# Output-projection stage: placement of the two-row tail load of the FFN output weights, and a one-block skew of the transpose and h-block work on PE, ACT and DVE

A Trainium2 kernel in raw Bass, reviewed for correctness before it was run.

## The reference

~~~python
import math
import jax
import jax.numpy as jnp
from jax import lax
import numpy as np
D_MODEL = 1024
BATCH = 1
SEQ = 512
DEPTH = 2
N_MIXERS = 2
GDN_HEADS = 8
GDN_DK = 128
GDN_DV = 128
GDN_CONV = 4
GDN_CHUNK = 64
GDN_IN = 2 * GDN_HEADS * GDN_DK + 2 * GDN_HEADS * GDN_DV + 2 * GDN_HEADS
DSA_HEADS = 16
DSA_QK_DIM = 64
DSA_V_DIM = 64
DSA_Q_LORA = 256
DSA_KV_LORA = 256
IDX_HEADS = 8
IDX_DIM = 64
TOPK_MAX = 256
Q_BLOCK = 128
DSA_IN = DSA_Q_LORA + DSA_KV_LORA + IDX_DIM + IDX_HEADS
FFN_HIDDEN = -(-8 * D_MODEL // (3 * 256)) * 256
NORM_EPS = 1e-6
L2_EPS = 1e-6
kernel_name = "hybrid_gdn_dsa_sandwich_adaln_trunk"
def rms_norm(x, g):
    xf = x.astype(jnp.float32)
    y = xf * lax.rsqrt(jnp.mean(xf * xf, axis=-1, keepdims=True) + NORM_EPS)
    return y.astype(x.dtype) * g
def layer_norm(x, g, b):
    xf = x.astype(jnp.float32)
    mu = jnp.mean(xf, axis=-1, keepdims=True)
    var = jnp.mean(jnp.square(xf - mu), axis=-1, keepdims=True)
    return ((xf - mu) * lax.rsqrt(var + NORM_EPS)).astype(x.dtype) * g + b
def l2_normalize(x):
    return x * lax.rsqrt(jnp.sum(x * x, axis=-1, keepdims=True) + L2_EPS)
def causal_dwconv(u, w):
    K, C = w.shape
    return lax.conv_general_dilated(
        u.astype(jnp.float32), w.astype(jnp.float32)[:, None, :],
        window_strides=(1,), padding=[(K - 1, 0)],
        dimension_numbers=('NWC', 'WIO', 'NWC'), feature_group_count=C)
def chunk_gated_delta_rule(q, k, v, g, beta):
    B, S, H, DK = q.shape
    DV = v.shape[-1]
    C = GDN_CHUNK
    N = S // C
    def chunks(t):
        t = t.reshape(B, N, C, H, *t.shape[3:])
        return jnp.moveaxis(t, (1, 3), (0, 2))
    q, k, v, g, beta = chunks(q), chunks(k), chunks(v), chunks(g), chunks(beta)
    G = jnp.cumsum(g, axis=-1)
    pos = jnp.arange(C)
    lower = pos[:, None] >= pos[None, :]
    strict = pos[:, None] > pos[None, :]
    decay = jnp.exp(jnp.where(lower, G[..., :, None] - G[..., None, :], -jnp.inf))
    kb = k * beta[..., None]
    L = jnp.where(strict, jnp.einsum('nbhid,nbhjd->nbhij', kb, k) * decay, 0.0)
    A = L + jnp.eye(C, dtype=L.dtype)
    u = lax.linalg.triangular_solve(A, v * beta[..., None], left_side=True, lower=True)
    w = lax.linalg.triangular_solve(A, kb * jnp.exp(G)[..., None], left_side=True, lower=True)
    attn = jnp.einsum('nbhid,nbhjd->nbhij', q, k) * decay
    g_last = G[..., -1]
    q_g = q * jnp.exp(G)[..., None]
    k_g = k * jnp.exp(g_last[..., None] - G)[..., None]
    def step(state, xs):
        u_c, w_c, qg_c, kg_c, attn_c, gl_c = xs
        v_new = u_c - jnp.einsum('bhck,bhkv->bhcv', w_c, state)
        o_c = (jnp.einsum('bhck,bhkv->bhcv', qg_c, state)
               + jnp.einsum('bhij,bhjv->bhiv', attn_c, v_new))
        state = (state * jnp.exp(gl_c)[..., None, None]
                 + jnp.einsum('bhck,bhcv->bhkv', kg_c, v_new))
        return state, o_c
    state0 = jnp.zeros((B, H, DK, DV), jnp.float32)
    _, o = lax.scan(step, state0, (u, w, q_g, k_g, attn, g_last))
    return jnp.moveaxis(o, (0, 2), (1, 3)).reshape(B, S, H, DV)
def gdn_mixer(h, w_in, conv_w, a_log, dt_bias, norm_g, w_out):
    B, S, _ = h.shape
    H = GDN_HEADS
    HK = GDN_HEADS * GDN_DK
    HV = GDN_HEADS * GDN_DV
    proj = h @ w_in
    qkv, z, b_raw, a_raw = jnp.split(proj, [2 * HK + HV, 2 * HK + 2 * HV, 2 * HK + 2 * HV + H], axis=-1)
    qkv = jax.nn.silu(causal_dwconv(qkv, conv_w))
    q, k, v = jnp.split(qkv, [HK, 2 * HK], axis=-1)
    q = l2_normalize(q.reshape(B, S, H, GDN_DK)) * (GDN_DK ** -0.5)
    k = l2_normalize(k.reshape(B, S, H, GDN_DK))
    v = v.reshape(B, S, H, GDN_DV)
    beta = jax.nn.sigmoid(b_raw.astype(jnp.float32))
    g = -jnp.exp(a_log.astype(jnp.float32)) * jax.nn.softplus(
        a_raw.astype(jnp.float32) + dt_bias.astype(jnp.float32))
    o = chunk_gated_delta_rule(q, k, v, g, beta)
    o = rms_norm(o, norm_g) * jax.nn.silu(z.reshape(B, S, H, GDN_DV).astype(jnp.float32))
    return o.reshape(B, S, HV).astype(h.dtype) @ w_out
def dsa_mixer(h, w_in, q_norm_g, kv_norm_g, w_uq, w_uk, w_uv, w_qidx, kidx_ln_g, kidx_ln_b, w_out):
    B, S, _ = h.shape
    topk = min(TOPK_MAX, S // 4)
    proj = h @ w_in
    c_q, c_kv, k_idx, w_idx = jnp.split(
        proj, [DSA_Q_LORA, DSA_Q_LORA + DSA_KV_LORA, DSA_Q_LORA + DSA_KV_LORA + IDX_DIM], axis=-1)
    c_q = rms_norm(c_q, q_norm_g)
    c_kv = rms_norm(c_kv, kv_norm_g)
    q = (c_q @ w_uq).reshape(B, S, DSA_HEADS, DSA_QK_DIM)
    q_idx = (c_q @ w_qidx).reshape(B, S, IDX_HEADS, IDX_DIM)
    k_idx = layer_norm(k_idx, kidx_ln_g, kidx_ln_b)
    w_idx = w_idx * ((IDX_HEADS ** -0.5) * (IDX_DIM ** -0.5))
    nb = S // Q_BLOCK
    def blocks(t):
        return jnp.swapaxes(t.reshape(B, nb, Q_BLOCK, *t.shape[2:]), 0, 1)
    starts = jnp.arange(nb, dtype=jnp.int32) * Q_BLOCK
    key_pos = jnp.arange(S, dtype=jnp.int32)
    def attend_block(args):
        q_b, qi_b, wi_b, t0 = args
        t = t0 + jnp.arange(Q_BLOCK, dtype=jnp.int32)
        logits = jnp.einsum('bqhd,bsd->bqhs', qi_b, k_idx).astype(jnp.float32)
        score = jnp.einsum('bqh,bqhs->bqs', wi_b.astype(jnp.float32), jax.nn.relu(logits))
        score = jnp.where(key_pos[None, None, :] <= t[None, :, None], score, -jnp.inf)
        _, idx = lax.top_k(score, topk)
        valid = idx <= t[None, :, None]
        kv_sel = jax.vmap(lambda kv, i: kv[i])(c_kv, idx)
        q_lat = jnp.einsum('bqhd,hdc->bqhc', q_b, w_uk)
        s = jnp.einsum('bqhc,bqkc->bqhk', q_lat, kv_sel).astype(jnp.float32) * (DSA_QK_DIM ** -0.5)
        s = jnp.where(valid[:, :, None, :], s, -jnp.inf)
        p = jax.nn.softmax(s, axis=-1).astype(kv_sel.dtype)
        o_lat = jnp.einsum('bqhk,bqkc->bqhc', p, kv_sel)
        o = jnp.einsum('bqhc,hcv->bqhv', o_lat, w_uv)
        return o.reshape(B, Q_BLOCK, DSA_HEADS * DSA_V_DIM)
    o = lax.map(attend_block, (blocks(q), blocks(q_idx), blocks(w_idx), starts))
    o = jnp.swapaxes(o, 0, 1).reshape(B, S, DSA_HEADS * DSA_V_DIM)
    return o @ w_out
def swiglu(h, w_in, w_out):
    gate, up = jnp.split(h @ w_in, 2, axis=-1)
    return (jax.nn.silu(gate) * up) @ w_out
def _normal(key, shape, fan_in, gain=1.0):
    return jax.random.normal(key, shape, jnp.float32) * (gain * fan_in ** -0.5)
def setup_inputs(seed: int = 0) -> dict:
    key = jax.random.key(seed)
    ks = jax.random.split(key, 23)
    D = D_MODEL
    n_gdn = (DEPTH + N_MIXERS - 1) // N_MIXERS
    n_dsa = DEPTH // N_MIXERS
    HK = GDN_HEADS * GDN_DK
    HV = GDN_HEADS * GDN_DV
    nrm = lambda k, s: jax.random.normal(k, s, jnp.float32)
    x = nrm(ks[0], (BATCH, SEQ, D))
    c = nrm(ks[1], (BATCH, D))
    ada_w = _normal(ks[2], (DEPTH, D, 6 * D), D, 0.5)
    ada_b = 0.02 * nrm(ks[3], (DEPTH, 6 * D))
    norm_g = 1.0 + 0.05 * nrm(ks[4], (DEPTH, 4, D))
    ffn_w_in = _normal(ks[5], (DEPTH, D, 2 * FFN_HIDDEN), D)
    ffn_w_out = _normal(ks[6], (DEPTH, FFN_HIDDEN, D), FFN_HIDDEN)
    gdn_w_in = _normal(ks[7], (n_gdn, D, GDN_IN), D)
    gdn_conv_w = _normal(ks[8], (n_gdn, GDN_CONV, 2 * HK + HV), GDN_CONV)
    gdn_a_log = jnp.log(jax.random.uniform(ks[9], (n_gdn, GDN_HEADS), jnp.float32, 1.0, 16.0))
    dt = jnp.exp(jax.random.uniform(ks[10], (n_gdn, GDN_HEADS), jnp.float32,
                                    math.log(1e-3), math.log(1e-1)))
    gdn_dt_bias = dt + jnp.log(-jnp.expm1(-dt))
    gdn_norm_g = 1.0 + 0.05 * nrm(ks[11], (n_gdn, GDN_DV))
    gdn_w_out = _normal(ks[12], (n_gdn, HV, D), HV)
    dsa_w_in = _normal(ks[13], (n_dsa, D, DSA_IN), D)
    dsa_q_norm_g = 1.0 + 0.05 * nrm(ks[14], (n_dsa, DSA_Q_LORA))
    dsa_kv_norm_g = 1.0 + 0.05 * nrm(ks[15], (n_dsa, DSA_KV_LORA))
    dsa_w_uq = _normal(ks[16], (n_dsa, DSA_Q_LORA, DSA_HEADS * DSA_QK_DIM), DSA_Q_LORA)
    dsa_w_uk = _normal(ks[17], (n_dsa, DSA_HEADS, DSA_QK_DIM, DSA_KV_LORA), DSA_KV_LORA)
    dsa_w_uv = _normal(ks[18], (n_dsa, DSA_HEADS, DSA_KV_LORA, DSA_V_DIM), DSA_KV_LORA)
    dsa_w_qidx = _normal(ks[19], (n_dsa, DSA_Q_LORA, IDX_HEADS * IDX_DIM), DSA_Q_LORA)
    dsa_kidx_ln_g = 1.0 + 0.05 * nrm(ks[20], (n_dsa, IDX_DIM))
    dsa_kidx_ln_b = 0.02 * nrm(ks[21], (n_dsa, IDX_DIM))
    dsa_w_out = _normal(ks[22], (n_dsa, DSA_HEADS * DSA_V_DIM, D), DSA_HEADS * DSA_V_DIM)
    return {"x": x, "c": c, "ada_w": ada_w, "ada_b": ada_b, "norm_g": norm_g,
            "ffn_w_in": ffn_w_in, "ffn_w_out": ffn_w_out,
            "gdn_w_in": gdn_w_in, "gdn_conv_w": gdn_conv_w, "gdn_a_log": gdn_a_log,
            "gdn_dt_bias": gdn_dt_bias, "gdn_norm_g": gdn_norm_g, "gdn_w_out": gdn_w_out,
            "dsa_w_in": dsa_w_in, "dsa_q_norm_g": dsa_q_norm_g, "dsa_kv_norm_g": dsa_kv_norm_g,
            "dsa_w_uq": dsa_w_uq, "dsa_w_uk": dsa_w_uk, "dsa_w_uv": dsa_w_uv,
            "dsa_w_qidx": dsa_w_qidx, "dsa_kidx_ln_g": dsa_kidx_ln_g,
            "dsa_kidx_ln_b": dsa_kidx_ln_b, "dsa_w_out": dsa_w_out}
def reference(x, c, ada_w, ada_b, norm_g, ffn_w_in, ffn_w_out,
              gdn_w_in, gdn_conv_w, gdn_a_log, gdn_dt_bias, gdn_norm_g, gdn_w_out,
              dsa_w_in, dsa_q_norm_g, dsa_kv_norm_g, dsa_w_uq, dsa_w_uk, dsa_w_uv,
              dsa_w_qidx, dsa_kidx_ln_g, dsa_kidx_ln_b, dsa_w_out):
    c_act = jax.nn.silu(c)
    for layer in range(DEPTH):
        mod = c_act @ ada_w[layer] + ada_b[layer]
        sh_m, sc_m, ga_m, sh_f, sc_f, ga_f = [m[:, None, :] for m in jnp.split(mod, 6, axis=-1)]
        h = rms_norm(x, norm_g[layer, 0]) * (1.0 + sc_m) + sh_m
        j = layer // N_MIXERS
        if layer % N_MIXERS == 0:
            y = gdn_mixer(h, gdn_w_in[j], gdn_conv_w[j], gdn_a_log[j], gdn_dt_bias[j],
                          gdn_norm_g[j], gdn_w_out[j])
        else:
            y = dsa_mixer(h, dsa_w_in[j], dsa_q_norm_g[j], dsa_kv_norm_g[j], dsa_w_uq[j],
                          dsa_w_uk[j], dsa_w_uv[j], dsa_w_qidx[j], dsa_kidx_ln_g[j],
                          dsa_kidx_ln_b[j], dsa_w_out[j])
        x = x + (1.0 + ga_m) * rms_norm(y, norm_g[layer, 1])
        h = rms_norm(x, norm_g[layer, 2]) * (1.0 + sc_f) + sh_f
        y = swiglu(h, ffn_w_in[layer], ffn_w_out[layer])
        x = x + (1.0 + ga_f) * rms_norm(y, norm_g[layer, 3])
    return x
_drawn_inputs = setup_inputs
def setup_inputs(seed=0):
    import zlib
    import numpy as np
    out = dict(_drawn_inputs(seed))
    spreads = {}
    factors = {'dsa_kidx_ln_b': 3.846}
    for name, (base, spread) in spreads.items():
        noise = np.random.default_rng([zlib.crc32(name.encode()), seed]).standard_normal(out[name].shape)
        drawn = base * np.exp(spread * noise) if base else spread * noise
        out[name] = jnp.asarray(drawn.astype(out[name].dtype))
    for name, factor in factors.items():
        out[name] = (out[name] * factor).astype(out[name].dtype)
    return out
~~~

## The kernel before

This version passed the check below.

Parts that the change does not touch are left out, as marked.

~~~python
from contextlib import ExitStack
import concourse.bass as bass
from concourse import mybir
F32 = mybir.dt.float32
F32R = mybir.dt.float32r
ALU = mybir.AluOpType
ACT = mybir.ActivationFunctionType
AX_X = mybir.AxisListType.X
P = 128
BIG = 1.0e30
TAKEN = -3.0e38
EPS = 1e-6
class Chain:
    def __init__(self, eng, sem):
        self.eng, self.sem, self.n, self.turns = eng, sem, 0, None
    def inc(self, ins):
        ins.then_inc(self.sem, 1)
        self.n += 1
    def wait(self):
        self.eng.wait_ge(self.sem, self.n if self.turns is None else self.turns + self.n)
    def __call__(self, ins):
        self.inc(ins)
# ... lines 23 to 47 left out
def build_trunk(nc, x, c, ada_w, ada_b, norm_g, ffn_w_in, ffn_w_out,
# ... lines 49 to 51 left out
    _, S, D = x.shape
    DC = D // P
    NB = S // P
    FC = ffn_w_out.shape[1] // P
    H = gdn_a_log.shape[1]
    CONV = gdn_conv_w.shape[1]
    QKV = gdn_conv_w.shape[2] // P
    HG = 4
    NG = H // HG
    AH, DH, LAT = dsa_w_uk.shape[1:]
    LC = LAT // P
    IH = dsa_w_qidx.shape[2] // DH
    SMALL = DH + IH
    TOPK = min(256, S // 4)
    PARTS = [8, 8, 6]
    assert S == 512 and D == 1024 and H == 8 and QKV == 24 and sum(PARTS) == FC
    assert LAT == 256 and DH == 64 and AH == 16 and IH == 8 and TOPK == P
    Q_GDN_IN = 0
    N_GDN_IN = (QKV + H) // 4
    Q_GDN_OUT = Q_GDN_IN + N_GDN_IN
    Q_FFN = [Q_GDN_OUT + 2, 0]
    N_FFN = sum(p // 2 + 2 for p in PARTS)
    Q_DSA = Q_FFN[0] + N_FFN
    Q_DSA_OUT = Q_DSA + 3
    Q_FFN[1] = Q_DSA_OUT + 2
    with ExitStack() as ctx:
# ... lines 78 to 106 left out
        VEC = DC + 8 * DC + 1 + 2 * LC
# ... lines 108 to 114 left out
        coef = fixed("coef", [P, 2, 4, DC])
        raw = [fixed(f"raw{i}", [P, 8, 256]) for i in range(2)]
        w_hi = fixed("w_hi", [P, 4, 1024], F32R)
        w_lo = fixed("w_lo", [P, 4, 1024], F32R)
# ... lines 119 to 189 left out
        ckv_lo = dsa("ckv_lo", [P, LC, S], F32R)
        q_at = dsa.at
        q_t = dsa("q_t", [P, 8, S])
        k_at = dsa.at
# ... lines 194 to 203 left out
        rsum = dsa("rsum", [P, 2, 8])
        latent = fixed("latent", [P, 2, LC, S], at=q_at)
        sq_lat = fixed("sq_lat", [P, 2, LC, S], at=k_at)
        o_t_hi = fixed("o_t_hi", [P, 8, S], F32R, at=q_at)
        o_t_lo = fixed("o_t_lo", [P, 8, S], F32R, at=k_at)
        att = Region(o_tok_at)
# ... lines 210 to 215 left out
        rsum_t = att("rsum_t", [P, P])
        assert att.at <= q_at
        cb_at = (nc.sbuf_usable_end - 4096) // 32 * 32
        assert max(ffn.at, dsa.at, att.at) <= cb_at
# ... lines 220 to 223 left out
        CB = [cb_gdn, cb_late, cb_late, cb_late]
        LATE = [late_gdn, late_ffn, late_dsa, late_ffn]
        CDIAG = [state[:, :, :], cdiag_ffn[:, :, :], silu_g[:, :, :].rearrange("p a (b n) -> p (a b) n", n=P),
# ... lines 227 to 231 left out
        ps = ctx.enter_context(nc.psum_tensor("ps", [P, 8, S], F32))
        sems = {}
        def sem(name):
            if name not in sems:
                sems[name] = ctx.enter_context(nc.semaphore(name))
            return sems[name]
        raw_in = [sem(f"raw_in{i}") for i in range(2)]
        vec_in, x_in = sem("vec_in"), sem("x_in")
        hi_done, lo_done, tile_done = sem("hi_done"), sem("lo_done"), sem("tile_done")
        ada_here = [sem(f"ada_here{i}") for i in range(2)]
        ada_late = [sem(f"ada_late{i}") for i in range(2)]
        ada_used, ada_mm = sem("ada_used"), sem("ada_mm")
        def raw_tile(s, kc=8):
            return raw[s // 2][:, 0:kc, (s % 2) * P:(s % 2 + 1) * P]
        def split_tile(w, s, kc=8):
            return w[:, s, 0:kc * P].rearrange("p (k n) -> p k n", n=P)
        def f32(t):
            return t.bitcast(F32)
        def flat(t):
            return t.rearrange("p a b -> p (a b)")
        def gain(layer, k, d):
# ... lines 253 to 256 left out
        SQ_BASE = [0, 2]
        def load_quad(sp, q, src_a, src_b, kc=8):
            for side, src in enumerate((src_a, src_b)):
                if not (isinstance(q, int) and q == 0):
                    sp.wait_ge(lo_done, q * 4 - 2 + 2 * side)
                if isinstance(src, list):
                    for dst, part, signal in src:
                        sp.dma_start(dst, part).then_inc(signal, 16)
                else:
                    sp.dma_start(raw[side][:, 0:kc, :], src).then_inc(raw_in[side], 16)
        def slab_here(j):
            if not isinstance(j, int) or j > 3:
# ... lines 269 to 285 left out
        def act_split(act, q, s, kc=8, src=None, dst=None, free=None):
            act.wait_ge(raw_in[s // 2], q * 16 + 16)
            if free is not None:
                act.wait_ge(*free)
# ... lines 290 to 293 left out
        def split(eng, ops, q, s, kc=8, src=None, dst=None):
            eng.wait_ge(hi_done, q * 4 + s + 1)
            lo, hi = (split_tile(w, s, kc) if dst is None else dst(w) for w in (w_lo, w_hi))
            ops.tensor_tensor(lo, raw_tile(s, kc) if src is None else src, f32(hi),
                              ALU.subtract).then_inc(lo_done, 1)
        def dve_split(dve, q, s, kc=8, src=None, dst=None):
            split(dve, nc.vector, q, s, kc, src, dst)
        def pe_tile(pe, q, s, r_hi, r_lo, kc=8, before=None, ready=None, to=None):
            pe.wait_ge(lo_done, q * 4 + s + 1)
            if before:
                before()
# ... lines 305 to 313 left out
        def pe_first_quad(pe, q, r_hi, r_lo, ready, before=None, after=None, between=None):
            side = 2
            pe.wait_ge(lo_done, q * 4 + 4)
            for s in range(4):
                if before:
                    before(s)
            def product(s, k):
# ... lines 321 to 323 left out
                return nc.tensor.matmul(ps[:, s, :], lo, r_hi[:, k, :], start=False, stop=k == DC - 1)
            for k in range(side):
                ready(k)
                for s in range(4):
# ... lines 328 to 330 left out
            for s in range(4):
                for k in range(side, DC):
                    if s == 0:
                        ready(k)
# ... lines 335 to 413 left out
        def pe_bcast(pe, n):
            pe.wait_ge(sem("x_diag"), diag_no(1, NB - 1) + n + 1)
            nc.tensor.matmul(ps[:, 5, :], ones[:, :], flat(diag[:, :, :]), start=True, stop=True)\
                .then_inc(sem("root_out"), 1)
        def act_first(act):
# ... lines 419 to 447 left out
                    last = nc.tensor.matmul(ps[:, d % 4, b * P:(b + 1) * P], x_t[:, b, d * P:(d + 1) * P],
                                            diag[:, b, :], start=True, stop=True)
                last.then_inc(sem("h_mm"), 1)
        def dve_first_h(dve):
            def low(d):
                dve.wait_ge(sem("h_rounded"), d + 1)
                nc.vector.tensor_tensor(h_lo[:, d, :], h_raw[:, d, :], f32(h_hi[:, d, :]), ALU.subtract)\
                    .then_inc(sem("h_made"), 1)
            for d in range(DC):
                dve.wait_ge(sem("h_affine"), d + 1)
                nc.vector.tensor_scalar(h_raw[:, d, :], h_raw[:, d, :], coef[:, 0, 0, d:d + 1],
                                        shift(0, 0, d), ALU.mult, ALU.add).then_inc(sem("h_scaled"), 1)
                if d:
                    low(d - 1)
            low(DC - 1)
            h_here(dve, 0, DC - 1)
        def raw_half(s):
            return flat(raw[s // 2][:, :, :])[:, (s % 2) * 1024:(s % 2 + 1) * 1024]
        OUT_Q = [Q_GDN_OUT, Q_FFN[0] + N_FFN - 2, Q_DSA_OUT, Q_FFN[1] + N_FFN - 2]
        OUT_H = [2, 3, 5]
        OUT_NORM = [(0, 2), (1, 0), (1, 2)]
        OUT_K = [DC, PARTS[2], DC, PARTS[2]]
        def load_out(sp, q, w, kc):
            w = rows(w)
            for q_at, k0 in ((q, 0), (q + 1, 4)):
                n = min(4, kc - k0) // 2
                dst = [flat(raw[side][:, :, :])[:, 0:n * 1024].rearrange("p (k n) -> p k n", n=1024)
                       for side in range(2)]
                load_quad(sp, q_at, [(dst[0], w[:, k0:k0 + n, :], raw_in[0])],
                          [(dst[1], w[:, k0 + n:k0 + 2 * n, :], raw_in[1])])
        def out_views(m, q, s):
            if q == OUT_Q[m]:
                return raw_half(s), lambda w: w[:, s, :]
            late = LATE[m]
            if OUT_K[m] == DC:
                return raw_half(s), lambda w: late[0 if w is w_hi else 1][:, s, :]
            return flat(raw[s // 2][:, :, :])[:, (s % 2) * S:(s % 2 + 1) * S], \
                lambda w: late[0 if w is w_hi else 1][:, s // 2, (s % 2) * S:(s % 2 + 1) * S]
        def out_split_act(act, m, q, s, free=None):
            src, dst = out_views(m, q, s)
            act_split(act, q, s, src=src, dst=dst, free=free)
        def out_split(eng, ops, m, q, s):
            src, dst = out_views(m, q, s)
            split(eng, ops, q, s, src=src, dst=dst)
        def out_hi_pool(pool, q, s):
            src, dst = out_views(2, q, s)
            pool.wait_ge(raw_in[s // 2], q * 16 + 16)
            pool.wait_ge(sem("relu_used"), 3 * IH)
            nc.gpsimd.tensor_copy(dst(w_hi), src).then_inc(hi_done, 1)
        def next_split_act(act, q, s):
            act_split(act, q, s, free=(tile_done, 4 * (q - 2) + s + 1))
        def dve_cdiag(dve, m, tile, layer):
            nc.vector.tensor_tensor(tile, over_heads(ident[:, :], DC), along(coef[:, layer, 1 + 2 * (m % 2), :]),
                                    ALU.mult).then_inc(sem("x_diag"), 1)
        def pe_cb(pe, m, bank0):
            src = CDIAG[m].rearrange("p (a b) n -> p a (b n)", a=2)
            pe.wait_ge(sem("x_diag"), 2 if m == 0 else diag_no(m - 1, NB - 1) + 1 if m == 1 else diag_no(m - 1, -1))
            for j in range(2):
                last = nc.tensor.matmul(ps[:, bank0 + j, :], ones[:, :], src[:, j, :], start=True, stop=True)
            last.then_inc(sem("h_mm"), 1)
        def act_cb(act, m, bank0):
            act.wait_ge(sem("h_mm"), DC + 1 if m == 0 else turn_no(m - 1, 3, 1) + 1 if m == 1 else turn_no(m - 1, 2, 1) + 1)
            for j in range(2):
# ... lines 511 to 520 left out
        Y_MM = [0, 20, 28, 48]
        def y_half(m, b, j):
            return ps[:, 2 * (b % 2) + j, :] if m % 2 == 0 else y_ffn[:, b, j * S:(j + 1) * S]
        def pe_turn_x(pe, m, b):
            pe.wait_ge(sem("x_diag"), diag_no(m, b))
            if b >= 2:
                pe.wait_ge(sem("h_made"), 8 * OUT_H[m] + 2 * (b - 2) + 2)
            for g in range(2):
                for d in range(4):
# ... lines 530 to 535 left out
        def pe_out(pe, m, q, kc, s_hi, s_lo, ready=None, free=None):
            late = LATE[m]
            for b in range(NB):
# ... lines 539 to 544 left out
                def product(k, j):
                    hi, lo = (w_hi[:, k, :], w_lo[:, k, :]) if k < 4 else (late[0][:, k - 4, :], late[1][:, k - 4, :])
                    cols, toks, to = slice(j * S, (j + 1) * S), slice(b * P, (b + 1) * P), 2 * (b % 2) + j
                    nc.tensor.matmul(ps[:, to, :], s_hi[:, k, toks], hi[:, cols], start=k == 0, stop=False)
                    nc.tensor.matmul(ps[:, to, :], s_hi[:, k, toks], lo[:, cols], start=False, stop=False)
                    return nc.tensor.matmul(ps[:, to, :], s_lo[:, k, toks], hi[:, cols], start=False, stop=k == kc - 1)
                for k in range(4):
                    if b == 0:
                        pe.wait_ge(lo_done, 4 * q + k + 1)
                        if ready:
                            ready(k)
                    if m == 0 and k == 0:
                        gdn_out_ready(pe, b, k)
                    for j in range(2):
                        last = product(k, j)
                    if b == NB - 1:
                        last.then_inc(tile_done, 1)
                for j in range(2):
                    for k in range(4, kc):
                        if b == 0:
                            per = 4 // (kc - 4)
                            pe.wait_ge(lo_done, 4 * q + 4 + (k - 4) * per + (per if per == 1 else j + 1))
                            if ready and j == 0:
                                ready(k)
                        if m == 0 and j == 0 and k == 4:
                            gdn_out_ready(pe, b, k)
                        last = product(k, j)
                    last.then_inc(sem("y_mm"), 1)
                    if j == 0 and b and m < 3:
                        pe_turn_x(pe, m, b - 1)
            if 1 <= m < 3:
                pe_cb(pe, m + 1, 0)
            if m < 3:
                pe_turn_x(pe, m, NB - 1)
        def act_out(act, m, nxt):
            def h_block(b):
                hm, (layer, k) = OUT_H[m], OUT_NORM[m]
                toks = slice(b * P, (b + 1) * P)
                act.wait_ge(sem("h_mm"), turn_no(m, b, 0))
                for d in range(4):
                    nc.scalar.activation(h_raw[:, d, toks], ps[:, 4 + 2 * (b % 2), d * P:(d + 1) * P],
                                         ACT.Identity, scale=coef[:, layer, k, d:d + 1],
                                         bias=shift(layer, 3 * (k // 2), d)).then_inc(sem("h_affine"), 1)
                act.wait_ge(sem("h_affine"), DC + 16 * m + 4 * b + 4)
                nc.scalar.activation(h_hi[:, 0:4, toks], h_raw[:, 0:4, toks], ACT.Copy)\
                    .then_inc(sem("h_rounded"), 1)
                act.wait_ge(sem("h_scaled"), DC + 16 * m + 4 * b + 4)
                nc.scalar.activation(h_hi[:, 4:8, toks], h_raw[:, 4:8, toks], ACT.Copy)\
                    .then_inc(sem("h_rounded"), 1)
            for b in range(NB):
                for j in range(2):
                    if m % 2:
                        act.wait_ge(sem("y_added"), 8 * (m // 2) + 2 * b + j + 1)
                    else:
                        act.wait_ge(sem("y_mm"), Y_MM[m] + 2 * b + j + 1)
                    act.wait_ge(sem("row_sq"), sq_no(m, b, 0) + j)
                    nc.scalar.activation(tmp[:, 2, :], y_half(m, b, j), ACT.Square, scale=D ** -0.5,
                                         accum_out=row_stat[:, 0, b, j:j + 1]).then_inc(sem("row_sq"), 1)
                if m == 3:
                    continue
                for j, made in enumerate(("x_pool", "x_made")):
                    act.wait_ge(sem(made), NB * m + b + 1)
                    act.wait_ge(sem("row_sq"), sq_no(m, b, 1) + j)
                    nc.scalar.activation(tmp[:, 2, :], x_t[:, b, j * S:(j + 1) * S], ACT.Square, scale=D ** -0.5,
                                         accum_out=row_stat[:, 1, b, j:j + 1]).then_inc(sem("row_sq"), 1)
                if m and b == NB - 1:
                    act_cb(act, m + 1, 0)
                if b == 2:
                    nxt(0)
                h_block(b)
                if b == 2:
                    nxt(1)
            if m < 3:
                nxt(2)
                nxt(3)
        def dve_out(dve, m, nxt):
            def scaled(b):
                if m % 2:
                    for j in range(2):
                        dve.wait_ge(sem("y_mm"), Y_MM[m] + 2 * b + j + 1)
                        nc.vector.tensor_tensor(y_half(m, b, j), y_half(m, b, j), ps[:, 2 * (b % 2) + j, :],
                                                ALU.add).then_inc(sem("y_added"), 1)
                dve.wait_ge(sem("row_sq"), sq_no(m, b, 0) + 2)
                nc.vector.scalar_tensor_tensor(row_var[:, 0, b:b + 1], row_stat[:, 0, b, 0:1], EPS,
                                               row_stat[:, 0, b, 1:2], ALU.add, ALU.add).then_inc(sem("row_made"), 1)
                if b == 0:
                    dve.wait_ge(sem("cb_out"), 2 * m + 2)
                dve.wait_ge(sem("row_root"), row(m, b, 0) + 2)
                if b:
                    dve.wait_ge(sem("x_pool"), NB * m + b)
                    dve.wait_ge(sem("x_made"), NB * m + b)
                for j in range(2):
                    nc.vector.scalar_tensor_tensor(tmp[:, j, :], y_half(m, b, j), row_rinv[:, 0, b:b + 1],
                                                   CB[m][:, j * S:(j + 1) * S], ALU.mult, ALU.mult)\
                        .then_inc(sem("y_scaled"), 1)
                dve.wait_ge(sem("y_scaled"), 8 * m + 2 * b + 2)
                if m == 0 and b == 0:
                    dve.wait_ge(x_in, 32)
                nc.vector.tensor_tensor(x_t[:, b, S:2 * S], x_t[:, b, S:2 * S], tmp[:, 1, :], ALU.add)\
                    .then_inc(sem("x_made"), 1)
            def root(b):
                dve.wait_ge(sem("row_sq"), sq_no(m, b, 1) + 2)
                nc.vector.scalar_tensor_tensor(row_var[:, 1, b:b + 1], row_stat[:, 1, b, 0:1], EPS,
                                               row_stat[:, 1, b, 1:2], ALU.add, ALU.add).then_inc(sem("row_made"), 1)
                dve.wait_ge(sem("row_root"), row(m, b, 1) + 2)
                nc.vector.tensor_scalar(diag[:, b, :], ident[:, :], row_rinv[:, 1, b:b + 1], None, ALU.mult)\
                    .then_inc(sem("x_diag"), 1)
            def h_block(b):
                hm, (layer, k) = OUT_H[m], OUT_NORM[m]
                toks = slice(b * P, (b + 1) * P)
                dve.wait_ge(sem("h_mm"), turn_no(m, b, 1))
                for d in range(4, 8):
                    nc.vector.tensor_scalar(h_raw[:, d, toks], ps[:, 5 + 2 * (b % 2), (d - 4) * P:(d - 3) * P],
                                            coef[:, layer, k, d:d + 1], shift(layer, 3 * (k // 2), d),
                                            ALU.mult, ALU.add).then_inc(sem("h_scaled"), 1)
                for g in range(2):
                    dve.wait_ge(sem("h_rounded"), 8 * hm + 2 * b + g + 1)
                    part = slice(4 * g, 4 * g + 4)
                    nc.vector.tensor_tensor(h_lo[:, part, toks], h_raw[:, part, toks], f32(h_hi[:, part, toks]),
                                            ALU.subtract).then_inc(sem("h_made"), 1)
            for b in range(NB):
                scaled(b)
                if m == 3:
                    continue
                root(b)
                if b == 2:
                    nxt(0)
                h_block(b)
                if b == 2:
                    nxt(1)
            if m < 3:
                nxt(2)
                nxt(3)
                h_here(dve, OUT_H[m], 7)
        def pool_out(pool, m):
            for b in range(NB):
                pool.wait_ge(sem("row_made"), row(m, b, 0) + 2)
                nc.gpsimd.tensor_tensor(row_rinv[:, 0, b:b + 1], row_var[:, 0, b:b + 1], half[:, 0:1], ALU.pow)\
                    .then_inc(sem("row_root"), 1)
                pool.wait_ge(sem("y_scaled"), 8 * m + 2 * b + 1)
                if m == 0 and b == 0:
                    pool.wait_ge(x_in, 32)
                nc.gpsimd.tensor_tensor(x_t[:, b, 0:S], x_t[:, b, 0:S], tmp[:, 0, :], ALU.add)\
                    .then_inc(sem("x_pool"), 1)
                if m == 3:
                    continue
                pool.wait_ge(sem("row_made"), row(m, b, 1) + 2)
                nc.gpsimd.tensor_tensor(row_rinv[:, 1, b:b + 1], row_var[:, 1, b:b + 1], half[:, 0:1], ALU.pow)\
                    .then_inc(sem("row_root"), 1)
        def h_block_here(eng, m, k):
            eng.wait_ge(sem("h_made"), 8 * m + 7 + (k >= 4))
        def h_here(eng, m, d):
            eng.wait_ge(sem("h_made"), 8 * m + d + 1)
        N_TILES = 4 * N_GDN_IN
        COLS = [1024, 1536, 2048, 2560, 3072, 3584, 0, 512]
        TO_KEYS, TO_VALUES, TO_GATES, TO_QUERIES = 0, 8, 16, 24
        UNITS = NB * NG
        def channel(n):
# ... lines 703 to 769 left out
        def pe_gates(pe):
# ... lines 771 to 776 left out
            last.then_inc(sem("small_mm"), 1)
        small_at_eu = flat(eu[0:2 * H, 28:32, :])
        def act_gates_out(act):
            act.wait_ge(sem("small_mm"), 1)
# ... lines 781 to 831 left out
        def pe_grow(pe, m):
            pe.wait_ge(sem("j_made"), m + 1)
            if m >= 2:
                pe.wait_ge(sem("d_made"), m - 1)
            nc.tensor.matmul(ps[:, 2 + m % 2, :], ones[:, :], flat(unit(eu, m)), start=True, stop=True)\
                .then_inc(sem("grow_mm"), 1)
        def dve_d(dve, m):
# ... lines 839 to 922 left out
        def dve_eliminate(dve, ch, steps):
            if steps[0] == 1:
                dve.wait_ge(sem("bt_cut"), 2)
            for j in steps:
                n = 31 - j
                prod = flat(state[:, :, :])[:, 0:j * n].rearrange("p (a b) -> p a b", b=n)
                ch(tt(prod, bt[:, 0:j, j].unsqueeze(2).to_broadcast([P, j, n]),
                      bt[:, j, j + 1:32].unsqueeze(1).to_broadcast([P, j, n]), ALU.mult))
# ... lines 931 to 977 left out
        MID = [2, 3, 5, 6]
# ... lines 979 to 1031 left out
        ELIMINATE = {17: range(1, 5), 18: range(5, 9), 19: range(9, 13), 20: range(13, 17), 21: range(17, 24),
# ... lines 1033 to 1285 left out
        def o_normed(pool, m):
            pool.wait_ge(sem("var_made"), m + 1)
            at = slice(HG * m, HG * m + HG)
            nc.gpsimd.tensor_tensor(rinv[:, at], var[:, at], half[:, at], ALU.pow).then_inc(sem("o_root"), 1)
            pool.wait_ge(sem("o_root"), m + 1)
# ... lines 1291 to 1391 left out
        Y_FFN = [0, 16]
# ... lines 1393 to 1406 left out
        def ffn_sp(sp, layer):
            w_in, w_out = rows(ffn_w_in[layer]), ffn_w_out[layer]
            for p in range(3):
# ... lines 1410 to 1416 left out
                if p == 2:
                    load_out(sp, q + n, part, kc)
                    break
                part = rows(part)
                for j in range(2):
                    dst = [flat(raw[side][:, :, :]).rearrange("p (k n) -> p k n", n=S) for side in range(2)]
                    cols = slice(j * S, (j + 1) * S)
                    load_quad(sp, q + n + j, [(dst[0], part[:, 0:4, cols], raw_in[0])],
                              [(dst[1], part[:, 4:8, cols], raw_in[1])])
        def half_split_act(act, q, s):
            act_split(act, q, s, src=raw_half(s), dst=lambda w: w[:, s, :])
        def half_split(dve, q, s):
            split(dve, nc.vector, q, s, src=raw_half(s), dst=lambda w: w[:, s, :])
        def ffn_act(act, layer):
            m = 1 + 2 * layer
            for p in range(3):
                q, n, c0 = part_quads(layer, p)
                def epilogue(i, s):
# ... lines 1435 to 1440 left out
                    else:
                        act.wait_ge(sem("ffn_mul"), ci * 2 + s - 1)
                        out = g_hi[:, i * 2 + s - 2, :] if isinstance(i, int) else \
                            flat(g_hi[:, bass.ds(i * 2 + s - 2, 1), :])
                        nc.scalar.activation(out, gated[:, s - 2, :], ACT.Copy).then_inc(sem("ffn_hi"), 1)
                def body(i):
# ... lines 1447 to 1453 left out
                if p == 2:
                    for s in range(4):
                        out_split_act(act, m, q + n + 1, s, (tile_done, 4 * (q + n)))
                    break
                for s in range(4):
                    half_split_act(act, q + n + 1, s)
# ... lines 1460 to 1463 left out
        def ffn_dve(dve, ch, layer):
            m = 1 + 2 * layer
            for p in range(3):
                q, n, c0 = part_quads(layer, p)
                j0 = 10 + 6 * p
                def epilogue(i, s, split):
# ... lines 1470 to 1479 left out
                    one = bass.ds(i * 2 + s - 2, 1)
                    nc.vector.tensor_tensor(flat(g_lo[:, one, :]), gated[:, s - 2, :], f32(flat(g_hi[:, one, :])),
                                            ALU.subtract).then_inc(sem("ffn_lo"), 1)
                def ada(i, s):
# ... lines 1484 to 1499 left out
                if p == 2:
# ... lines 1501 to 1504 left out
                    dve.wait_ge(y_out, Y_FFN[layer] + 16)
                    break
                y0 = Y_FFN[layer] + 8 * p
                for j in range(2):
# ... lines 1509 to 1518 left out
        def ffn_pe(pe, layer, m):
            for p in range(3):
# ... lines 1521 to 1542 left out
                if p == 2:
# ... lines 1544 to 1546 left out
                    pe_out(pe, 1 + 2 * layer, q + n, PARTS[2], g_hi, g_lo, ready=gated_here, free=pair_free)
                    break
                for j in range(2):
                    for b in range(NB):
                        if j == 0:
                            bank_free(b)
                        else:
                            pe.wait_ge(y_out, y0 + b + 1)
                        toks = slice(b * P, (b + 1) * P)
                        for k in range(PARTS[p]):
                            if b == 0 and k % 2 == 0:
                                pe.wait_ge(lo_done, 4 * (q + n + j) + k // 2 + 1)
                            if b == 0 and j == 0:
                                gated_here(k)
                            hi, lo = (w[:, k // 2, k % 2 * S:(k % 2 + 1) * S] for w in (w_hi, w_lo))
                            nc.tensor.matmul(ps[:, b, :], g_hi[:, k, toks], hi, start=k == 0, stop=False)
                            nc.tensor.matmul(ps[:, b, :], g_hi[:, k, toks], lo, start=False, stop=False)
                            last = nc.tensor.matmul(ps[:, b, :], g_lo[:, k, toks], hi, start=False,
                                                    stop=k == PARTS[p] - 1)
                            if b == NB - 1 and k % 2:
                                last.then_inc(tile_done, 1)
                        if b < NB - 1:
                            last.then_inc(sem("y_mm"), 1)
                        if layer == 0 and b == 0:
                            pe_ada(pe, 13 + 6 * p + j)
                if layer == 0 and p == 0:
                    pe_cb(pe, 1, 4)
        def dsa_views(quad, s):
            if quad == 1 and s == 0:
                n = DC * SMALL
                return raw_half(0)[:, 0:n], lambda w: w[:, 0, 0:n]
            return raw_half(s), lambda w: w[:, s, :]
        def dsa_sp(sp):
            w_in = rows(dsa_w_in[0])
            load_quad(sp, Q_DSA, w_in[:, :, 0:LAT], w_in[:, :, LAT:2 * LAT])
            small = raw_half(0)[:, 0:DC * SMALL].rearrange("p (k n) -> p k n", k=DC)
            qi = raw_half(1).rearrange("p (k n) -> p k n", k=LC)
            uq = flat(raw[1][:, :, :]).rearrange("p (k n) -> p k n", k=LC)
            load_quad(sp, Q_DSA + 1,
                      [(small, w_in[:, :, 2 * LAT:], raw_in[0]), (qi, rows(dsa_w_qidx[0]), x_in)],
                      [(uq, rows(dsa_w_uq[0]), raw_in[1])])
            uk = flat(raw[0][:, :, :]).rearrange("p (h n) -> p h n", n=LAT)
            uv = flat(raw[1][:, :, :]).rearrange("p (k h v) -> p k h v", k=LC, v=DH)
            uv_src = dsa_w_uv[0].rearrange("h (k p) v -> p k h v", p=P)
            load_quad(sp, Q_DSA + 2, [(uk, dsa_w_uk[0].rearrange("(g a) d n -> (a d) g n", a=2), raw_in[0])],
                      [(uv[:, 0, :, :], uv_src[:, 0, :, :], raw_in[1]),
                       (uv[:, 1, :, :], uv_src[:, 1, :, :], x_in)])
            load_out(sp, Q_DSA_OUT, dsa_w_out[0], DC)
        def dsa_split_act(act, quad, s):
            src, dst = dsa_views(quad, s)
            if (quad, s) == (1, 1):
                act.wait_ge(x_in, 48)
            if (quad, s) == (2, 3):
                act.wait_ge(x_in, 64)
            act_split(act, Q_DSA + quad, s, src=src, dst=dst)
        def dsa_split_dve(dve, quad, s):
            src, dst = dsa_views(quad, s)
            dve_split(dve, Q_DSA + quad, s, src=src, dst=dst)
        def dsa_split_pool(pool, quad, s):
            src, dst = dsa_views(quad, s)
            split(pool, nc.gpsimd, Q_DSA + quad, s, src=src, dst=dst)
        def mm3(out, l_hi, l_lo, r_hi, r_lo, first, last):
            nc.tensor.matmul(out, l_hi, r_hi, start=first, stop=False)
            nc.tensor.matmul(out, l_hi, r_lo, start=False, stop=False)
            return nc.tensor.matmul(out, l_lo, r_hi, start=False, stop=last)
        AT_QI, AT_Q, AT_UK, AT_K, AT_V = 0, 4, 12, 20, 28
        LAST = {3: 4 * Q_DSA + 6, 11: 4 * Q_DSA + 8, 18: 4 * Q_DSA + 9, 19: 4 * Q_DSA + 10, 35: 4 * Q_DSA + 12}
# ... lines 1614 to 1618 left out
        def dsa_in_pe(pe, m):
            for s in range(4):
                pe_tile(pe, Q_DSA, s, h_hi, h_lo, ready=(lambda k: h_block_here(pe, m, k)) if s == 0 else None)
                if s == 2:
                    pe_stats(pe, 0, sq_lat[:, 0, :, :], LC)
            pe.wait_ge(lo_done, 4 * Q_DSA + 5)
            w = [t[:, 0, 0:DC * SMALL].rearrange("p (k n) -> p k n", n=SMALL) for t in (w_hi, w_lo)]
            for k in range(DC):
# ... lines 1627 to 1635 left out
            pe.wait_ge(sem("lat_made"), LC)
            pe.wait_ge(lo_done, 4 * Q_DSA + 6)
            wq = [t[:, 1, :].rearrange("p (k n) -> p k n", k=LC) for t in (w_hi, w_lo)]
            for j in range(4):
# ... lines 1640 to 1650 left out
        def indexer_pe(pe, b):
# ... lines 1652 to 1656 left out
            for j in range(IH):
                t = (b - 1) * IH + j
                if t >= 4:
                    pe.wait_ge(sem("relu_made"), t - 3)
                lanes = slice(64 * (j % 2), 64 * (j % 2) + 64)
                nc.tensor.matmul(ps[:, 4 + t % 4, 0:n], qi_t[lanes, j // 2, b * P:(b + 1) * P],
                                 kn_t[lanes, 0:n], start=True, stop=True).then_inc(sem("logit_mm"), 1)
        def dsa_q_pe(pe):
            for j in range(8):
# ... lines 1666 to 1669 left out
                if j == 0:
                    pe.wait_ge(lo_done, 4 * Q_DSA + 8)
                cols = slice(j * P, (j + 1) * P)
                for k in range(LC):
                    last = mm3(ps[:, j % 4, :], w_hi[:, 2 + k, cols], w_lo[:, 2 + k, cols],
# ... lines 1675 to 1679 left out
        def dsa_uk_pe(pe):
            pe.wait_ge(lo_done, 4 * Q_DSA + 10)
            t = 0
            for w in (w_hi, w_lo):
# ... lines 1684 to 1695 left out
        def dsa_keys_pe(pe):
            for j in range(8):
# ... lines 1698 to 1700 left out
                for k in range(LC):
                    cols = slice(j * P, (j + 1) * P)
                    last = mm3(ps[:, j % 4, :], uk_hi[:, k, cols], uk_lo[:, k, cols],
                               ckv_hi[:, k, :], ckv_lo[:, k, :], k == 0, k == LC - 1)
                last.then_inc(sem("proj_mm"), 1)
        def dsa_v_pe(pe):
            for j in range(8):
                b, cols = j // 2, slice(j % 2 * 512, j % 2 * 512 + 512)
                blk = slice(b * P, (b + 1) * P)
                if j < 4:
                    pe.wait_ge(sem("proj_out"), AT_K + j + 5)
                else:
                    pe.wait_ge(sem("proj_out"), AT_V + j - 3)
                if j == 0:
                    pe.wait_ge(lo_done, 4 * Q_DSA + 12)
                for k in range(LC):
                    last = mm3(ps[:, j % 4, :], ckv_hi[:, k, blk], ckv_lo[:, k, blk],
# ... lines 1718 to 1722 left out
        def dsa_in_act(act):
            for s in range(4):
                act.wait_ge(tile_done, 4 * Q_DSA + s + 1)
                nc.scalar.activation(latent[:, s // 2, s % 2, :], ps[:, s, :], ACT.Copy).then_inc(sem("lat_here"), 1)
                nc.scalar.activation(sq_lat[:, s // 2, s % 2, :], ps[:, s, :], ACT.Square).then_inc(sem("sq_made"), 1)
                dsa_split_act(act, 1, s)
            act.wait_ge(tile_done, 4 * Q_DSA + 5)
            nc.scalar.activation(kx_t[0:SMALL, :], ps[0:SMALL, 6, :], ACT.Copy).then_inc(sem("small_out"), 1)
            latent_hi_act(act, 0)
# ... lines 1732 to 1841 left out
        NU = 4 * (AH // 2)
        def u_of(i, b):
            return NB * i + b
        def att_pe(pe):
            def scores(u):
# ... lines 1847 to 1850 left out
                for a in range(2):
                    lanes = slice(DH * a, DH * a + DH)
                    last = nc.tensor.matmul(ps[:, 2 * (u % 2) + a, 0:n], q_t[lanes, i, b * P:(b + 1) * P],
                                            k_t[lanes, i, 0:n], start=True, stop=True)
# ... lines 1855 to 1978 left out
        N_MISC = 5
# ... lines 1980 to 2065 left out
        def _(act):
# ... lines 2067 to 2075 left out
            ffn_act(act, 0)
            act_out(act, 1, lambda s: next_split_act(act, Q_DSA, s))
            dsa_in_act(act)
            dsa_qkv_act(act, lambda s: out_split_act(act, 2, Q_DSA_OUT, s))
# ... lines 2080 to 2084 left out
        def _(dve):
# ... lines 2086 to 2114 left out
            ffn_dve(dve, ch, 0)
            dve_out(dve, 1, lambda s: dve_split(dve, Q_DSA, s))
            dsa_in_dve(dve, ch)
            score_dve(dve, ch, 1)
# ... lines 2119 to 2121 left out
            top_dve(dve, ch, [2, 3])
            dve.wait_ge(lo_done, 4 * Q_DSA + 12)
            att_dve(dve)
            dve.wait_ge(lo_done, 4 * Q_DSA_OUT + 4)
            for s in range(4):
                out_split(dve, nc.vector, 2, Q_DSA_OUT + 1, s)
# ... lines 2128 to 2158 left out
_INS = ["x", "c", "ada_w", "ada_b", "norm_g", "ffn_w_in", "ffn_w_out", "gdn_w_in", "gdn_conv_w", "gdn_a_log",
        "gdn_dt_bias", "gdn_norm_g", "gdn_w_out", "dsa_w_in", "dsa_q_norm_g", "dsa_kv_norm_g", "dsa_w_uq",
        "dsa_w_uk", "dsa_w_uv", "dsa_w_qidx", "dsa_kidx_ln_g", "dsa_kidx_ln_b", "dsa_w_out"]
_OUTS = [((1, 512, 1024), "float32")]
def kernel(**inputs):
# ... lines 2164 to 2169 left out
    for name in _INS:
        a = _np.ascontiguousarray(inputs[name])
        arrays[f"in_{name}_dram"] = a
        args.append(nc.dram_tensor(f"in_{name}_dram", a.shape, _mybir.dt.from_np(a.dtype), kind="ExternalInput").ap())
    for i, (shape, dtype) in enumerate(_OUTS):
        dt = _mybir.dt.from_np(_np.dtype(dtype))
        args.append(nc.dram_tensor(f"out_{i}_dram", shape, dt, kind="ExternalOutput").ap())
# ... lines 2177 to 2180 left out
~~~

## The change

The tail quad of each FFN output projection has only two weight rows, so both are placed in `raw[0]`. They can then be fetched as soon as the first two tiles of the preceding quad are split, without waiting for `raw[1]`. The transposes and h-block work of token block b-1 are moved behind the matmuls, squares and scaling of block b, so that PE, ACT and DVE wait less on each other. A wait in `dsa_sp` keeps the next load off `raw[0]` until all four tail tiles are split.

~~~diff
--- before.py
+++ after.py
@@ -470,8 +470,14 @@
         def load_out(sp, q, w, kc):
             w = rows(w)
             for q_at, k0 in ((q, 0), (q + 1, 4)):
                 n = min(4, kc - k0) // 2
+                if n == 1:
+                    sp.wait_ge(lo_done, q_at * 4 - 2)
+                    for side in range(2):
+                        sp.dma_start(flat(raw[0][:, :, :])[:, side * 1024:(side + 1) * 1024], w[:, k0 + side, :])\
+                            .then_inc(raw_in[side], 16)
+                    break
                 dst = [flat(raw[side][:, :, :])[:, 0:n * 1024].rearrange("p (k n) -> p k n", n=1024)
                        for side in range(2)]
                 load_quad(sp, q_at, [(dst[0], w[:, k0:k0 + n, :], raw_in[0])],
                           [(dst[1], w[:, k0 + n:k0 + 2 * n, :], raw_in[1])])
@@ -480,9 +486,9 @@
                 return raw_half(s), lambda w: w[:, s, :]
             late = LATE[m]
             if OUT_K[m] == DC:
                 return raw_half(s), lambda w: late[0 if w is w_hi else 1][:, s, :]
-            return flat(raw[s // 2][:, :, :])[:, (s % 2) * S:(s % 2 + 1) * S], \
+            return flat(raw[0][:, :, :])[:, s * S:(s + 1) * S], \
                 lambda w: late[0 if w is w_hi else 1][:, s // 2, (s % 2) * S:(s % 2 + 1) * S]
         def out_split_act(act, m, q, s, free=None):
             src, dst = out_views(m, q, s)
             act_split(act, q, s, src=src, dst=dst, free=free)
@@ -569,10 +575,10 @@
                         if m == 0 and j == 0 and k == 4:
                             gdn_out_ready(pe, b, k)
                         last = product(k, j)
                     last.then_inc(sem("y_mm"), 1)
-                    if j == 0 and b and m < 3:
-                        pe_turn_x(pe, m, b - 1)
+                if b and m < 3:
+                    pe_turn_x(pe, m, b - 1)
             if 1 <= m < 3:
                 pe_cb(pe, m + 1, 0)
             if m < 3:
                 pe_turn_x(pe, m, NB - 1)
@@ -601,8 +607,10 @@
                     nc.scalar.activation(tmp[:, 2, :], y_half(m, b, j), ACT.Square, scale=D ** -0.5,
                                          accum_out=row_stat[:, 0, b, j:j + 1]).then_inc(sem("row_sq"), 1)
                 if m == 3:
                     continue
+                if b:
+                    h_block(b - 1)
                 for j, made in enumerate(("x_pool", "x_made")):
                     act.wait_ge(sem(made), NB * m + b + 1)
                     act.wait_ge(sem("row_sq"), sq_no(m, b, 1) + j)
                     nc.scalar.activation(tmp[:, 2, :], x_t[:, b, j * S:(j + 1) * S], ACT.Square, scale=D ** -0.5,
@@ -610,12 +618,11 @@
                 if m and b == NB - 1:
                     act_cb(act, m + 1, 0)
                 if b == 2:
                     nxt(0)
-                h_block(b)
-                if b == 2:
                     nxt(1)
             if m < 3:
+                h_block(NB - 1)
                 nxt(2)
                 nxt(3)
         def dve_out(dve, m, nxt):
             def scaled(b):
@@ -648,16 +655,19 @@
                                                row_stat[:, 1, b, 1:2], ALU.add, ALU.add).then_inc(sem("row_made"), 1)
                 dve.wait_ge(sem("row_root"), row(m, b, 1) + 2)
                 nc.vector.tensor_scalar(diag[:, b, :], ident[:, :], row_rinv[:, 1, b:b + 1], None, ALU.mult)\
                     .then_inc(sem("x_diag"), 1)
-            def h_block(b):
-                hm, (layer, k) = OUT_H[m], OUT_NORM[m]
+            def h_scale(b):
+                layer, k = OUT_NORM[m]
                 toks = slice(b * P, (b + 1) * P)
                 dve.wait_ge(sem("h_mm"), turn_no(m, b, 1))
                 for d in range(4, 8):
                     nc.vector.tensor_scalar(h_raw[:, d, toks], ps[:, 5 + 2 * (b % 2), (d - 4) * P:(d - 3) * P],
                                             coef[:, layer, k, d:d + 1], shift(layer, 3 * (k // 2), d),
                                             ALU.mult, ALU.add).then_inc(sem("h_scaled"), 1)
+            def h_low(b):
+                hm = OUT_H[m]
+                toks = slice(b * P, (b + 1) * P)
                 for g in range(2):
                     dve.wait_ge(sem("h_rounded"), 8 * hm + 2 * b + g + 1)
                     part = slice(4 * g, 4 * g + 4)
                     nc.vector.tensor_tensor(h_lo[:, part, toks], h_raw[:, part, toks], f32(h_hi[:, part, toks]),
@@ -665,15 +675,21 @@
             for b in range(NB):
                 scaled(b)
                 if m == 3:
                     continue
+                if b:
+                    h_scale(b - 1)
+                if 0 < b < NB - 1:
+                    h_low(b - 1)
                 root(b)
+                if b == NB - 1:
+                    h_low(b - 1)
                 if b == 2:
                     nxt(0)
-                h_block(b)
-                if b == 2:
                     nxt(1)
             if m < 3:
+                h_scale(NB - 1)
+                h_low(NB - 1)
                 nxt(2)
                 nxt(3)
                 h_here(dve, OUT_H[m], 7)
         def pool_out(pool, m):
@@ -1577,8 +1593,9 @@
                 return raw_half(0)[:, 0:n], lambda w: w[:, 0, 0:n]
             return raw_half(s), lambda w: w[:, s, :]
         def dsa_sp(sp):
             w_in = rows(dsa_w_in[0])
+            sp.wait_ge(lo_done, Q_DSA * 4)
             load_quad(sp, Q_DSA, w_in[:, :, 0:LAT], w_in[:, :, LAT:2 * LAT])
             small = raw_half(0)[:, 0:DC * SMALL].rearrange("p (k n) -> p k n", k=DC)
             qi = raw_half(1).rearrange("p (k n) -> p k n", k=LC)
             uq = flat(raw[1][:, :, :]).rearrange("p (k n) -> p k n", k=LC)
~~~

## The check

The check is the build for the chip, then a run in the instruction-level simulator with its race detector on. The run must end, and the outputs must be finite and agree with the reference within bounds. The ways it can end:

A. it passes
B. a data race: two accesses to the same memory (SBUF, PSUM or DRAM) that nothing orders, a PSUM bank conflict among them
C. a semaphore race: a wait that different increments can meet, or an increment or clear that is not ordered with a wait and can change what the wait sees
D. deadlock or hang: instructions wait on each other for ever, whether the build finds the cycle, the simulator stops, or the run times out
E. NaN or inf turns up in an output or on the way
F. wrong values: finite, but they differ from the reference by more than the check allows
G. a read of memory that was never written or still holds another tile's data, or an access out of bounds
H. the build refuses the kernel: no space, an operand or instruction that the hardware rules do not allow, or a check of the builder such as low-precision accumulation
I. the chip stops the program with an error

## The review, before the run

**Quad numbers.** `Q_GDN_OUT` = 8, `Q_FFN[0]` = 10, `N_FFN` = 6+6+5 = 17, `Q_DSA` = 27. The layer-0 FFN output quads are therefore 25 and 26. `Q_DSA_OUT` = 30 and `Q_FFN[1]` = 32, so layer 1 uses 47 and 48. The `n == 1` branch runs only for 26 and 48.

**`raw_in[1]` in the new branch: least trust.**
- Quad 25 goes through `load_quad`. Its side-1 DMA into `raw[1]` raises `raw_in[1]` from 400 to 416. ACT tiles 2 and 3 of quad 25 wait for 416 (`act.wait_ge(raw_in[s // 2], q * 16 + 16)`).
- SP then waits only `lo_done >= 26*4 - 2 = 102`, which means tiles 0 and 1 of quad 25 are split. Those two tiles depend on `raw_in[0]`.
- In the code shown, nothing on the path to 102 waits for `raw_in[1]`. SP nevertheless issues a second DMA with `.then_inc(raw_in[side], 16)`, side 1.
- Two DMAs can now be in flight on `raw_in[1]`, both counting from 400. The wait for 416 can be met by a mix of their increments, or by the new DMA alone while `raw[1]` is incomplete.
- The old path waited for `lo_done >= 104` before side 1. That required tile 3 of quad 25 to be split, so its wait on 416 had already passed.
- The shared SP queue is no substitute. The Trainium skill's DMA page says DMA completion is not FIFO per issuing engine, and asks for one semaphore per in-flight slot.
- Layer 1 repeats this with quads 47/48: the wait is for 768 and the gate is `lo_done >= 190`.

**`raw[0]` bytes.** The gate of 102 covers tiles 0 and 1, the last readers of both halves. The halves receive rows 4 and 5. `out_views` reads `s * S:(s + 1) * S` and writes `late[..][:, s // 2, (s % 2) * S ..]`, so indices and shapes agree. The next overwrite is quad 27, and `sp.wait_ge(lo_done, Q_DSA * 4)` covers tiles 2 and 3. Safe.

**PE order.** It becomes out0, out1, turn0, out2, turn1, out3, turn2, cb, turn3. `h_mm` increments keep their sequence, so `turn_no` and the `act_cb` count still fit. Turn b still precedes out b+2. Turn2 waits for `x_diag` of block 2, which follows all reads of y block 2, so `pe_cb` may reuse banks 0 and 1.

**Banks 4 to 7.** Turn b uses `4 + 2*(b % 2) + g` and for b >= 2 waits for `h_made` of block b-2. ACT and DVE of block b-1 use the other pair.

**Deadlock trace.**
- ACT squares y(b) before `h_block(b-1)`. DVE runs `scaled(b)` before `h_scale(b-1)`. PE issues out b before turn b-1.
- For odd m, ACT's `y_added` wait needs only out b and the start of `scaled(b)`.
- At b = 3, `h_scale(2)` precedes `root(3)`. That releases ACT's `h_block(2)`, then the x squares that `root(3)` needs. `h_low(2)` may follow.
- At b = 2, `nxt(0)` and `nxt(1)` wait for `tile_done` from the first products of out3. These need turn1 and the y banks of block 1, both already released. No cycle.

**Counts.** `row_sq`, `row_made`, `h_affine`, `h_scaled`, `h_rounded` and `h_made` increment in the same order and number as before, with eight `h_made` per stage. m = 3 still exits before any h work.

**`cb_late` reuse.** `act_cb` still follows the `x_pool` and `x_made` waits of block 3, so DVE has finished reading the old contents.

**Same-engine reads.** `h_low` g = 1 reads `h_raw` written by `h_scale`. It is covered by `h_rounded`, which follows ACT's `h_scaled` wait.

**Numerics.** The arithmetic and accumulation order are unchanged. Nothing new is read unwritten if the semaphore means what it should.

**Conclusion.** The skew closes. The tail load leaves `raw_in[1]` with two unordered increments. A pass would need the detector to treat one queue's completions as ordered.

Chances: A 22%, B 9%, C 60%, D 4%, E 1%, F 2%, G 1%, H 1%, I 0%.

Forecast: C

## The result

The version failed with a semaphore race.

~~~text
SemaphoreRace: Activation (I-1685) waits for semaphore $101 raw_in1 >= 416, which can be met by SP (I-313) (incremented it to 416) and also by SP (I-316) (incremented it to 432): on hardware the wait may pass after either.
~~~

## The repair

A later version passed the same check. Against the failing version:

~~~diff
--- before.py
+++ after.py
@@ -466,20 +466,20 @@
         OUT_Q = [Q_GDN_OUT, Q_FFN[0] + N_FFN - 2, Q_DSA_OUT, Q_FFN[1] + N_FFN - 2]
         OUT_H = [2, 3, 5]
         OUT_NORM = [(0, 2), (1, 0), (1, 2)]
         OUT_K = [DC, PARTS[2], DC, PARTS[2]]
         def load_out(sp, q, w, kc):
             w = rows(w)
             for q_at, k0 in ((q, 0), (q + 1, 4)):
                 n = min(4, kc - k0) // 2
                 if n == 1:
-                    sp.wait_ge(lo_done, q_at * 4 - 2)
                     for side in range(2):
+                        sp.wait_ge(lo_done, q_at * 4 - 2 + side)
                         sp.dma_start(flat(raw[0][:, :, :])[:, side * 1024:(side + 1) * 1024], w[:, k0 + side, :])\
                             .then_inc(raw_in[side], 16)
                     break
                 dst = [flat(raw[side][:, :, :])[:, 0:n * 1024].rearrange("p (k n) -> p k n", n=1024)
                        for side in range(2)]
                 load_quad(sp, q_at, [(dst[0], w[:, k0:k0 + n, :], raw_in[0])],
                           [(dst[1], w[:, k0 + n:k0 + 2 * n, :], raw_in[1])])
         def out_views(m, q, s):
             if q == OUT_Q[m]:
~~~

## Why

**The fault.** The new `n == 1` branch of `load_out` sends a second DMA to a semaphore whose previous increment may not have been consumed.

Its lines are `sp.wait_ge(lo_done, q_at * 4 - 2)`, followed by a loop over both sides that ends in `.then_inc(raw_in[side], 16)`. One gate covers both sides.

**The numbers.** For the layer-0 FFN the two output quads are 25 and 26.
- `load_quad` for quad 25 issues its side-1 load into `raw[1]`. It takes `raw_in[1]` from 400 to 416, which is 25*16 + 16.
- ACT waits for that value before tiles 2 and 3 of quad 25: `act.wait_ge(raw_in[s // 2], q * 16 + 16)`.
- The branch for quad 26 waits for `lo_done >= 26*4 - 2 = 102`. That says only that tiles 0 and 1 of quad 25 are split.
- Tiles 0 and 1 wait on `raw_in[0]`. Their completion says nothing about the `raw[1]` load.
- SP then issues the side-1 DMA of quad 26, which takes `raw_in[1]` to 432.

Both DMAs can thus be in flight while ACT still waits for 416. The message states this: the wait for `raw_in1 >= 416` can be met by I-313, which brings it to 416, and also by I-316, which brings it to 432. These two values identify I-313 as the side-1 load of quad 25 and I-316 as that of quad 26.

In the version before, side 1 of quad 26 waited in `load_quad` for `q * 4 - 2 + 2 = 104`. That gate came after tiles 2 and 3, so ACT had already passed its waits for 416.

The bytes are a separate matter. Both new DMAs write `raw[0]`, whose last readers are tiles 0 and 1, so 102 is enough to protect the buffer. It is not enough to protect the semaphore.

**The repair.** The wait moves into the loop and becomes `sp.wait_ge(lo_done, q_at * 4 - 2 + side)`. Side 0 keeps 102 and side 1 now waits for 103.

The value 103 means tile 2 of quad 25 is split. Its subtraction waits on `hi_done`. ACT's copy of tile 2, which raises `hi_done`, comes after the wait for `raw_in[1] >= 416`. When SP passes 103, that wait has been met by quad 25's load alone, because nothing later had been issued on that semaphore.

Tile 3 waits for the same value after tile 2 on ACT. The value is already reached, so a later increment cannot mislead it.

Side 0 needs no extra count. Tiles 0 and 1 waited for `raw_in[0] >= 416` before 102 could be reached.

This is a cure, not a silencing of the check: the wait at 416 now means that the data in `raw[1]` has landed. The added step has nothing to do with the bytes of `raw[0]`.

The rest of the change is untouched by the repair and passed with it. That includes the skew of the transposes and h-blocks on PE, ACT and DVE, the new addresses in `out_views`, and the `dsa_sp` wait for `Q_DSA * 4`.

**Not settled.** The message does not say whether I-1685 belongs to tile 2 or tile 3. Layer 1 has the same shape with quads 47 and 48 (wait for 768, gate 190). Whether the failing version would also have been reported there is not shown, since the tool names one place. The repaired line covers both layers. Waiting for 104 on side 1 should also work, as should giving the tail load its own semaphore if the waits for the tail tiles and the later `raw_in` counts are changed to match (neither was run).

## On a chip

It could do harm on a chip: increments of the quad-26 DMA from engines that finish early could fill the count to 416 while part of `raw[1]` is still stale, and ACT would then round old bytes into the output weights. This rests on the Trainium skill's page "DMA: Bandwidth & Descriptors", which reports stale reads on trn2 when two DMAs in flight share one semaphore. How often it would happen in this kernel is not shown.

## The review in hindsight

The review chose the right letter and named the cause. The deciding step was: "In the code shown, nothing on the path to 102 waits for `raw_in[1]`." It asked what the gate's count proves about the semaphore, separately from what it proves about the bytes of `raw[0]`. The wait for 416 that it named is the one in the tool's message; 400 and the gate 102 follow from the code. It also said why the old gate of 104 had been enough.

One clause was too strong: the wait could be met "by the new DMA alone while `raw[1]` is incomplete." The skill's DMA page says an engine's increment lands only after that engine's earlier writes. If both 128-partition loads use the same 16 engines, all 16 new increments would imply the old data had landed. The danger there is the mix of increments, which the review named in the same sentence.

The skew was judged safe, and the repaired version, which keeps it, passed.

## What to carry to other kernels

When a load is moved to another buffer and its gate is loosened to match, check the gate twice: once for the bytes it overwrites and once for the semaphore it increments. For each wait on a lower value of a shared counter, check that it, or an earlier wait for that value, has been passed before the next DMA on that counter is issued. Write down which wait each gate count proves. Issuing both DMAs from one queue does not order their completions.
